# A change to a kernel

A Trainium2 kernel in raw Bass. Each change is traced through the code before it is run; then its result is given, and at the end why.

## The inputs

From the reference program:

~~~python
D_MODEL = 2048
BATCH = 1
SEQ = 256
DEPTH = 1
DEC_BATCH = 8
DEC_SEQ = 4
PAST_LEN = 256
PAGE_SIZE = 128
GDN_HEADS = 8
GDN_DK = 128
GDN_DV = 128
GDN_CONV = 4
GDN_CHUNK = 64
GDN_QK_W = GDN_HEADS * GDN_DK
GDN_V_W = GDN_HEADS * GDN_DV
DSA_HEADS = 8
DSA_KV_HEADS = 2
DSA_HEAD_DIM = 128
IDX_HEADS = 8
IDX_DIM = 64
IDX_SCALE = IDX_HEADS ** -0.5 * IDX_DIM ** -0.5
DSA_TOPK = 256
Q_BLOCK = 128
ROPE_THETA = 500000.0
ROPE_FRACTION = 4
D_FF = 5632
FFN_CONV = 3
NORM_EPS = 1e-6
kernel_name = "hybrid_gdn_dsa_convffn_decode_step"
~~~

The reference program's inputs, by name, type and shape:

~~~text
x_prompt: float32 [1, 256, 2048]
x_sample: float32 [8, 4, 2048]
c_prompt: float32 [1, 2048]
c_sample: float32 [8, 2048]
cache_k: float32 [1, 20, 128, 2, 128]
cache_v: float32 [1, 20, 128, 2, 128]
cache_idx_k: float32 [1, 20, 128, 64]
page_table: int32 [8, 2]
state_gdn: float32 [1, 8, 8, 128, 128]
state_gdn_conv: float32 [1, 8, 3, 3072]
state_ffn_conv: float32 [1, 8, 2, 11264]
w_ada: float32 [1, 2048, 12288]
b_ada: float32 [1, 12288]
g_norm1: float32 [1, 2048]
w_in: float32 [1, 2048, 10328]
w_gdn_conv: float32 [1, 4, 3072]
a_log: float32 [1, 8]
dt_bias: float32 [1, 8]
g_gdn_norm: float32 [1, 128]
w_gdn_out: float32 [1, 1024, 2048]
w_dsa_out: float32 [1, 1024, 2048]
w_o: float32 [1, 2048, 2048]
g_norm2: float32 [1, 2048]
w_up: float32 [1, 2048, 11264]
w_ffn_conv: float32 [1, 3, 11264]
b_ffn_conv: float32 [1, 11264]
w_down: float32 [1, 5632, 2048]
g_final: float32 [2048]
~~~

## The kernel

This version passes the check below. Parts that the changes do not touch are left out, as marked.

~~~python
from contextlib import ExitStack
import numpy as np
import concourse.bass as bass
from concourse import mybir
P = 128
D_MODEL, SEQ, DB, TS = 2048, 256, 8, 4
PAGE, PAST, NPOOL = 128, 256, 20
H, DK, CONV = 8, 128, 4
QH, KV, HD = 8, 2, 128
IH, ID = 8, 64
D_FF, FCONV = 5632, 3
ROPE_THETA, EPS = 500000.0, 1e-6
NS = DB * TS
N = SEQ + NS
NC = 1 + DB
NCP = NC + NC % 2
KT = D_MODEL // P
KS, CT = 4, 2
SLOT = KS * CT * P
RAW, RAW_A = 8, 4
RING, RING_A = 4, 2
QKV_T, Z_T, DSA_T = 3 * H, H, 16
FT = D_FF // P
FC = 4
NCH = FT // FC
LV = 7
# ... lines 27 to 32 left out
V_BADA = 0
V_G1 = V_BADA + 6 * KT
V_G2 = V_G1 + KT
V_GF = V_G2 + KT
# ... lines 37 to 40 left out
V_ALL = V_GN + 1
# ... lines 42 to 51 left out
def constants():
# ... lines 53 to 94 left out
    cs[:NS, PAST:] = np.where(np.arange(TS)[None, :] <= t[:, None], -NEG_TAKEN, NEG_MASK)
    c["causal_s"] = cs
# ... lines 97 to 108 stand in the diff
    ds = bass.ds
    ctx = ExitStack()
    with ctx:
        base0 = ((nc.sbuf_base + 31) // 32) * 32
        class Place:
            def __init__(self, at):
                self.at = at
            def take(self, name, shape, dt=f32):
                size = 4 * int(np.prod(shape[1:]))
                t = nc.alloc_sbuf_tensor_at(name, shape, dt, offset=self.at)
                self.at += (size + 31) // 32 * 32
                return t
        fixed = Place(base0)
        const_at = fixed.at
        consts = fixed.take("consts", [P, sum(CONST_SIZE.values())])
        cv, off = {}, 0
# ... lines 125 to 130 left out
        maskb = cv["maskb"].rearrange("p (b i) -> p b i", b=DB)
        rope = cv["rope"].rearrange("p (m n) -> p m n", m=4)
        rotm = cv["rotm"].rearrange("p (m n) -> p m n", m=2)
        causal = cv["causal"].rearrange("p (c k) -> p c k", c=2)
        causal_s, sel, eps_c, one_c = cv["causal_s"], cv["sel"], cv["eps"], cv["one"]
        vec = fixed.take("vec", [P, V_ALL])
        ada = fixed.take("ada", [P, 6 * KT, NC])
# ... lines 138 to 143 stand in the diff
        rest_a = Place(fixed.at).take("rest_a", [P, RAW_A, KS, CT * P], f32r)
        raw_a = fixed.take("raw_a", [P, RAW_A, KS, CT * P])
        hi_a = fixed.take("hi_a", [P, RING_A, KS, CT * P], f32r)
        ring_at = fixed.at
        hi_b = fixed.take("hi_b", [P, RING - RING_A, KS, CT * P], f32r)
        rest_b = Place(fixed.at).take("rest_b", [P, RAW - RAW_A, KS, CT * P], f32r)
        raw_b = fixed.take("raw_b", [P, RAW - RAW_A, KS, CT * P])
        raw = [raw_a[:, r, :, :] for r in range(RAW_A)] + [raw_b[:, r, :, :] for r in range(RAW - RAW_A)]
        rest = [rest_a[:, r, :, :] for r in range(RAW_A)] + [rest_b[:, r, :, :] for r in range(RAW - RAW_A)]
        w_hi = [hi_a[:, q, :, :] for q in range(RING_A)] + [hi_b[:, q, :, :] for q in range(RING - RING_A)]
# ... lines 154 to 160 left out
        qkv = pl.take("qkv", [P, QKV_T, N])
        z = pl.take("z", [P, Z_T, N])
        dsa_at = pl.at
        dsa = pl.take("dsa", [P, DSA_T, N])
# ... lines 165 to 279 left out
        for q_ in (pl, gq, dt_, mp, fp):
            assert q_.at <= nc.sbuf_usable_end, (q_.at, nc.sbuf_usable_end)
        bank = [ctx.enter_context(nc.psum_tensor(f"bank{i}", [P, 512], f32)) for i in range(8)]
        def sem(name):
            return ctx.enter_context(nc.semaphore(name))
        raw_in = [sem(f"raw_in{i}") for i in range(RAW)]
        raw_free = [sem(f"raw_free{i}") for i in range(RAW)]
# ... lines 287 to 293 stand in the diff
        sq_ready, sq_used, ssq_ready, rs_ready = sem("sq_ready"), sem("sq_used"), sem("ssq_ready"), sem("rs_ready")
        h_t, h_hi_ready, h_lo_ready = sem("h_t"), sem("h_hi_ready"), sem("h_lo_ready")
        conv_y, conv_used = sem("conv_y"), sem("conv_used")
        small_done = sem("small_done")
        row_dve, row_act, row_tr, row_end = sem("row_dve"), sem("row_act"), sem("row_tr"), sem("row_end")
        G = {n: sem("gdn_" + n) for n in (
            "sq ssq rowm bc nrm br qk gram kt e d t1 t1t x xs dt t kss ra rt rs u us kend qkd sa S1 ks rb sb o osq "
            "oss on sin spout ssout dve act").split()}
        X = {n: sem("dsa_" + n) for n in (
            "load rot rotd vt vtd iqm idx rel acc newk topk q rotq s m p pn pt ptm pts o on ot end outd ikn").split()}
        g_sig, mix_done = sem("g_sig"), sem("mix_done")
        x_done = sem("x_done")
        sil_done, act_ready, down_done = sem("sil_done"), sem("act_ready"), sem("down_done")
        y_ready = sem("y_ready")
        used = [0] * 4
        gbase = {}
        for name, groups, sets in (("ada1", 2 * KT // CT, 2), ("qkv", QKV_T // CT, 2), ("z", Z_T // CT, 2),
                                   ("dsa", DSA_T // CT, 2), ("small", 1, 1), ("ada2", 4 * KT // CT, 1),
                                   ("out", 4 * (KT // CT), 4), ("wo", KT // CT, 4),
                                   ("ffn", NCH * (2 * FC // CT + KT // CT), 4)):
# ... lines 314 to 316 left out
        def grp(name, sets, g, i=0, per=0):
            return g % sets, gbase[name][g % sets] + g // sets + i * (per // sets)
        stretches, uses = [], [0] * RAW
        for first, end, size in ((0, BASE["ada2"], RAW), (BASE["ada2"], BASE["out"], RAW_A), (BASE["out"], NSLOTS, RAW)):
            stretches.append((first, end, size, list(uses)))
            for s_ in range(end - first):
                uses[s_ % size] += 1
        def raw_at(name, j, i=0, per=0):
# ... lines 325 to 330 stand in the diff
        LO_DVE = BASE["qkv"] // 2
        block = ctx.enter_context(nc.Block())
        @block.sync
        def _(sp):
            def load(r, use, slot):
                sp.wait_ge(raw_free[r], use + 1)
# ... lines 337 to 358 left out
        def _(pool):
            for r in range(RAW):
                pool.sem_inc(raw_free[r], 1)
            pool.sem_inc(ring_free, RING)
            pool.sem_inc(sq_used, 2)
            pool.sem_inc(h_lo_ready, 2)
            def lo(name, j, i=0, per=0):
                r, _ = raw_at(name, j, i, per)
                q, cnt = split_at(name, j, i, per)
                pool.wait_ge(hi_ready, cnt + 1)
                nc.gpsimd.tensor_tensor(rest[r], raw[r], w_hi[q].bitcast(f32), ALU.subtract).then_inc(lo_ready, 1)
            def h_rest(base):
                with pool.Fori(0, KT // 2) as i:
                    for s_ in range(2):
                        pool.wait_ge(h_hi_ready, i * 2 + base + s_ + 1)
# ... lines 374 to 382 left out
            nc.gpsimd.tensor_tensor(cact[:, :, 1, :], c_f[:, :, :], cact[:, :, 0, :].bitcast(f32), ALU.subtract).then_inc(c_ready, 1)
# ... lines 384 to 395 left out
        def _(act):
            A_ = nc.scalar.activation
            act.sem_inc(conv_used, 2)
            for g_ in range(4):
                act.sem_inc(grp_free[g_], 1)
# ... lines 401 to 403 left out
            act.dma_start(vec[:, :], A["vec"]).then_inc(const_in, 16)
            act.dma_start(heads_v[:, :], A["heads_v"]).then_inc(const_in, 16)
            act.dma_start(ptab[:, :], A["ptab"]).then_inc(X["load"], 16)
            def hi(name, j, i=0, per=0):
                r, use = raw_at(name, j, i, per)
                q, cnt = split_at(name, j, i, per)
                act.wait_ge(raw_in[r], use * 16 + 16)
                act.wait_ge(ring_free, cnt + 1 + (RING - RING_A if name == "ada2" else 0))
                A_(w_hi[q], raw[r], ACT.Copy).then_inc(hi_ready, 1)
# ... lines 413 to 415 left out
            A_(cact[:, :, 0, :], c_f[:, :, :], ACT.Copy).then_inc(c_ready, 1)
            def norm_stats(n):
                with act.Fori(0, KT // 2) as i:
                    for s_ in range(2):
                        if n == 0:
                            for j in range(4):
                                hi("ada1", 4 * s_ + j, i, 8)
                        act.wait_ge(sq_used, i * 2 + n * KT + s_ + 1)
                        A_(sq[:, s_, :], x[:, ds(i * 2 + s_, 1), :].rearrange("p k n -> p (k n)"),
                           ACT.Square).then_inc(sq_ready, 1)
                act.wait_ge(ssq_ready, n + 1)
                A_(rsb[:, :], bank[7][:, 0:N], ACT.Ln, bias=eps_c, scale=1.0 / D_MODEL)
                act.drain()
                A_(rsb[:, :], rsb[:, :], ACT.Exp, scale=-0.5).then_inc(rs_ready, 1)
            def h_round(base):
                with act.Fori(0, KT // 2) as i:
                    for s_ in range(2):
                        act.wait_ge(h_t, i * 2 + base + s_ + 1)
# ... lines 434 to 450 left out
            with act.Fori(0, 5) as i:
# ... lines 452 to 454 left out
                for j in range(4):
                    hi("qkv", LA + 4 + j, i, 8)
                silu_tiles(1, i, 2)
            for j in range(4):
                hi("qkv", 40 + LA + j)
            silu_tiles(10)
            for j in range(4):
# ... lines 462 to 469 stand in the diff
                act.drain()
                act.sem_inc(grp_free[bs], 1)
# ... lines 472 to 475 left out
            with act.Fori(0, 3) as i:
# ... lines 477 to 501 left out
            with act.Fori(0, H) as h:
                A_(sqb[:, 0, :], qkv[:, ds(h, 1), :].rearrange("p k n -> p (k n)"), ACT.Square)
                A_(sqb[:, 1, :], qkv[:, ds(h + H, 1), :].rearrange("p k n -> p (k n)"), ACT.Square).then_inc(G["sq"], 1)
# ... lines 505 to 511 left out
                for m in range(3):
                    last = A_(br[:, m, :], bank[4 + m][:, 0:N], ACT.Copy)
                last.then_inc(G["br"], 1)
# ... lines 515 to 517 left out
                for l in range(1, LV):
                    act.wait_ge(G["x"], h * (LV - 1) + l)
# ... lines 520 to 546 left out
            with ExitStack() as rs_:
                act.wait_ge(X["load"], 16)
                for b in range(DB):
                    for g in range(PAST // PAGE):
# ... lines 551 to 555 left out
                        act.dma_start(v_c[:, b, g, :],
                                      A["cv"][ds(pid, 1), :, :].rearrange("s p n -> (s p) n")).then_inc(X["load"], 16)
            act.wait_ge(X["rotd"], 7)
            act.dma_start(O["k"], dsa[:, QH:QH + KV, :].rearrange("p k n -> p (k n)")).then_inc(out_done, 16)
            act.dma_start(O["v"], dsa[:, QH + KV:QH + 2 * KV, :].rearrange("p k n -> p (k n)")).then_inc(out_done, 16)
# ... lines 561 to 567 left out
            for n in range(3 * IH):
                act.wait_ge(X["idx"], n + 1)
# ... lines 570 to 577 left out
            with act.Fori(0, QH) as h:
# ... lines 579 to 585 left out
                hi("ada2", 8 * H + 2, h, 8)
                hi("ada2", 8 * H + 3, h, 8)
                act.wait_ge(X["pt"], h + 1)
                A_(p_t[:, :, :].rearrange("p c n -> p (c n)"), bank[5][:, 0:3 * P], ACT.Copy).then_inc(X["pts"], 1)
# ... lines 590 to 597 stand in the diff
                last.then_inc(g_sig, 1)
                act.wait_ge(g_sig, (i * 2 + g0) * 2 + which + 1)
                act.sem_inc(grp_free[bs], 1)
# ... lines 601 to 604 left out
            def out_body(i, hold=0):
                for g0 in range(2):
                    for j in range(4):
                        hi("out", LA + 12 * g0 + j, i, 24)
                    gate_tiles(0, i, g0)
                    for j in range(4, 8):
                        hi("out", LA + 12 * g0 + j, i, 24)
                    gate_tiles(1, i, g0)
                    for j in range(8, 12):
# ... lines 614 to 621 stand in the diff
                    hi("wo", LA + j, i, 8)
            for j in range(24 + LA, 32):
                hi("wo", j)
# ... lines 625 to 628 left out
            def ffn_silu(c0, q0, i):
                for c in range(CT):
                    t = i * FC + c0 + c
                    act.wait_ge(conv_y, QKV_T + i * FC + c0 + c + 1)
                    A_(fsil[:, c, :], fy[:, c, :], ACT.Silu,
                       bias=vec[:, ds(t + V_BF, 1)]).then_inc(sil_done, 1)
# ... lines 635 to 655 left out
            act.wait_ge(down_done, NCH * KT)
# ... lines 657 to 660 left out
        def _(dve):
# ... lines 662 to 688 stand in the diff
                g_b = vec[:, gcol:gcol + KT].unsqueeze(2).to_broadcast([P, KT, NC])
                STT(amul[:, :, :], ada[:, (3 * sub + 1) * KT:(3 * sub + 2) * KT, :], 1.0, g_b, ALU.add, ALU.mult)
                dve.drain()
                dve.wait_ge(rs_ready, n + 1)
                with dve.Fori(0, KT // 2) as i:
# ... lines 694 to 705 left out
                    for s_ in range(2):
                        k = i * 2 + s_
                        sh = row(ada[:, ds(k + 3 * sub * KT, 1), :])
                        T_(hf[:, s_, SEQ:].rearrange("p (t b) -> p t b", b=DB), ht[:, s_, SEQ:].rearrange("p (t b) -> p t b", b=DB),
                           sh[:, 1:NC].unsqueeze(1).to_broadcast([P, TS, DB]), ALU.add).then_inc(h_t, 1)
# ... lines 711 to 715 left out
            def conv(psum, c, src, y, st, tile, tap0, taps, hist, ntile, keep):
# ... lines 717 to 719 left out
                for w_ in range(taps):
# ... lines 721 to 723 left out
                    if w_ == 0:
                        S_(y[:, c, 0:SEQ], sp_, wc, None, ALU.mult)
                        S_(y[:, c, SEQ:], ss_, wc, None, ALU.mult)
                        CP(row(keep[:, ds(tile, 1), :]), src[:, c, SEQ:SEQ + taps - 1])
                    else:
                        STT(y[:, c, 0:SEQ], sp_, wc, y[:, c, 0:SEQ], ALU.mult, ALU.add)
                        last = STT(y[:, c, SEQ:], ss_, wc, y[:, c, SEQ:], ALU.mult, ALU.add)
                    if w_ < taps - 1:
                        dve.drain()
# ... lines 733 to 740 stand in the diff
                        conv(bank[2 * bs + c], c, cin, cy, cst, t, V_WC, CONV, HI_S, QKV_T, cpt).then_inc(conv_y, 1)
                    dve.drain()
# ... lines 743 to 756 stand in the diff
            CP(sm_iw[:, :], bank[1][64:64 + H, 0:N])
            dve.drain()
            dve.sem_inc(grp_free[bs], 1)
            dve.sem_inc(small_done, 1)
            dve.wait_ge(row_act, 1)
            STT(sm_t[:, 1, :], sm_t[:, 0, :], 0.0, sm_a[:, :], ALU.max, ALU.add)
# ... lines 763 to 777 left out
            for c in range(2):
                S_(rows[:, 3, c * P:(c + 1) * P], rows[:, 0, c * P:(c + 1) * P], rows[:, 0, (c + 1) * P - 1:(c + 1) * P], None, ALU.subtract)
            T_(rows[:, 3, SEQ:].rearrange("p (t b) -> p t b", b=DB), rows[:, 0, SEQ:].rearrange("p (t b) -> p t b", b=DB),
               rows[:, 0, N - DB:N].unsqueeze(1).to_broadcast([H, TS, DB]), ALU.subtract).then_inc(row_dve, 1)
            dve.wait_ge(row_tr, 1)
            for t_, bk in ((gc_t, 2), (ke_t, 3)):
# ... lines 784 to 793 stand in the diff
                dve.wait_ge(G["nrm"], h + 1)
# ... lines 795 to 797 left out
                for c in range(2):
                    S_(e_p[:, c, :], br[:, 0, c * P:(c + 1) * P], gc_t[:, c, ds(h, 1)], 0.0, ALU.subtract, ALU.min)
# ... lines 800 to 843 left out
                for c in range(2):
                    T_(bt_p[:, :, c, :], at_p[:, c, :].unsqueeze(1).to_broadcast([P, LV - 1, P]), lev[:, 1:LV, :], ALU.mult)
                T_(bt_s[:, :], at_s[:, :], smask[0:NS, 2, :], ALU.mult)
                dve.wait_ge(G["t1t"], h + 1)
                CP(tt[:, 2:4, :].rearrange("p c n -> p (c n)"), bank[3][:, 0:2 * P])
                CP(tt_s[:, 1, :], bank[3][0:NS, 2 * P:2 * P + NS])
                dve.drain()
# ... lines 851 to 857 stand in the diff
                    T_(tv, tv, bank[5][:, 0:w_ * P], ALU.subtract)
                    if l == 1:
# ... lines 860 to 865 stand in the diff
                dve.sem_inc(G["S1"], 1)
                T_(st_out[:, :, :], st_in[:, :, :], br[:, 2, N - DB:N].unsqueeze(2).to_broadcast([P, DB, P]), ALU.mult)
# ... lines 868 to 875 left out
                for m, bk in enumerate((5, 7)):
                    so = st_out[:, 4 * m:4 * m + 4, :].rearrange("p b n -> p (b n)")
                    T_(so, so, bank[bk][:, :], ALU.add)
                dve.wait_ge(G["sb"], h + 1)
                STT(st_p[:, :], st_p[:, :], br[:, 2, SEQ - 1:SEQ], bank[3][:, 0:P], ALU.mult, ALU.add)
                CP(o_b[:, 0:SEQ], bank[2][:, 0:SEQ])
# ... lines 882 to 888 stand in the diff
                T_(o_b[:, :], o_b[:, :], row(z[:, ds(h, 1), :]), ALU.mult)
                dve.drain()
                CP(row(og_hi[:, ds(h, 1), :]), o_b[:, :])
# ... lines 892 to 897 stand in the diff
            turned = [(dsa[:, QH + m, :], 0) for m in range(KV)] + [(dsa[:, 12 + m, :], 1) for m in range(4)] + [(ikk[:, :], 1)]
# ... lines 899 to 934 left out
            sets = [(sc_p[:, 0, :], wk_p[:, 0, :], top8[:, 0, :]), (sc_p[:, 1, :], wk_p[:, 1, :], top8[:, 1, :]),
# ... lines 936 to 963 left out
            with dve.Fori(0, QH) as h:
# ... lines 965 to 996 left out
                CP(pn_t[0:NS, :], bank[6][0:NS, 2 * NS:3 * NS])
# ... lines 998 to 1000 left out
                for c in range(2):
                    S_(o_n[:, c, :], bank[7][:, c * P:(c + 1) * P], stat[:, 3, c:c + 1], None, ALU.mult)
# ... lines 1003 to 1023 stand in the diff
                        dve.sem_inc(grp_free[bs], 1)
                    for c in range(CT):
                        T_(mt[:, c, :], mt[:, c, :], sg[:, 1, c, :], ALU.add)
                    dve.drain()
                    for c in range(CT):
                        CP(row(mix[:, ds(i * 4 + 2 * g0 + c, 1), :]), mt[:, c, :])
# ... lines 1030 to 1035 left out
            def residual(psum, t, gate_tile, tmp):
                xt, gt = row(x[:, ds(t, 1), :]), row(ada[:, ds(gate_tile, 1), :])
                STT(xt[:, 0:SEQ], psum[:, 0:SEQ], gt[:, 0:1], xt[:, 0:SEQ], ALU.mult, ALU.add)
                T_(tmp.rearrange("p (t b) -> p t b", b=DB), psum[:, SEQ:N].rearrange("p (t b) -> p t b", b=DB),
                   gt[:, 1:NC].unsqueeze(1).to_broadcast([P, TS, DB]), ALU.mult)
                dve.drain()
                return T_(xt[:, SEQ:], xt[:, SEQ:], tmp, ALU.add)
# ... lines 1043 to 1050 stand in the diff
                    dve.drain()
                    dve.sem_inc(grp_free[bs], 1)
            scale_shift(1, 1)
            dve.drain()
# ... lines 1055 to 1062 stand in the diff
                    dve.drain()
# ... lines 1064 to 1071 stand in the diff
                    conv(bank[2 * bs + c], c, fin, fy, fst, t + FT, V_WF, FCONV, HI_F, 2 * FT, fpt)
                    dve.drain()
                    STT(act_f[:, c, :], fy[:, c, :], vec[:, ds(t + FT + V_BF, 1)], fsil[:, c, :], ALU.add, ALU.mult)
                dve.drain()
                dve.sem_inc(grp_free[bs], 1)
# ... lines 1077 to 1079 left out
                CP(ah, act_f[:, :, :])
                dve.drain()
                T_(al, act_f[:, :, :], ah.bitcast(f32), ALU.subtract)
                dve.drain()
# ... lines 1084 to 1091 stand in the diff
                        dve.sem_inc(down_done, 1)
                    dve.sem_inc(grp_free[bs], 1)
# ... lines 1094 to 1105 left out
            with dve.Fori(0, KT // 2) as i:
                for s_ in range(2):
                    k = i * 2 + s_
                    xt = row(x[:, ds(k, 1), :])
                    last = STT(xt, xt, vec[:, ds(k + V_GF, 1)], rsb[:, :], ALU.mult, ALU.mult)
# ... lines 1111 to 1113 left out
        def _(pe):
            MM = nc.tensor.matmul
            row = lambda a: a.rearrange("p k n -> p (k n)")
            def tr(out, in_, n):
                return nc.tensor.transpose(out, in_, ident[0:n, 0:n])
            def wait_rest(name, j, i, per):
                _, cnt = split_at(name, j, i, per)
                if name != "ada1":
                    pe.wait_ge(lo_ready, cnt + (1 - LO_DVE))
                elif j % 2 == 0:
# ... lines 1124 to 1154 stand in the diff
                pe.wait_ge(hi_ready, cnt + 1)
                for k in range(KS):
                    for c in range(CT):
                        w_ = w_hi[q][:, k, c * P:(c + 1) * P]
                        MM(banks[c][:, 0:N], w_, hi_of(k), start=(first and k == 0), stop=False)
                        ins = MM(banks[c][:, 0:N], w_, lo_of(k), start=False, stop=False)
                wait_rest(name, j, i, per)
                for k in range(KS):
                    for c in range(CT):
                        ins = MM(banks[c][:, 0:N], rest[r][:, k, c * P:(c + 1) * P], hi_of(k),
                                 start=False, stop=(last_ and k == KS - 1))
                        if k == 0 and c == 0:
                            ins.then_inc(ring_free, 1)
                ins.then_inc(raw_free[r], 1)
            def group(name, sets, g, j0, nslots, hi_t, lo_t, i=0, per_g=0, per_j=0, k0=0):
                bs, cnt = grp(name, sets, g, i, per_g)
                banks = (bank[2 * bs], bank[2 * bs + 1])
                pe.wait_ge(grp_free[bs], cnt + 1)
# ... lines 1173 to 1181 stand in the diff
                MM(bank[7][:, 0:N], ones, sq[:, s_ % 2, :], start=(s_ == 0), stop=(s_ == KT - 1)).then_inc(sq_used, 1)
            def norm_sum_all(n):
                for s_ in range(KT if n else 0):
                    norm_part(n, s_)
                pe.wait_ge(sq_used, (n + 1) * KT + 2)
                pe.sem_inc(ssq_ready, 1)
# ... lines 1188 to 1200 stand in the diff
            with pe.Fori(0, 6) as i:
                for g in range(2):
                    group("qkv", 2, g, 4 * g, 4, hh, hl, i, 2, 8)
            with pe.Fori(0, 2) as i:
# ... lines 1205 to 1209 left out
            group("small", 1, 0, 0, 4, hh, hl)
# ... lines 1211 to 1214 left out
                    ins = tr(bank[bk][0:w_, c * H:(c + 1) * H], rows[:, m, c * P:c * P + w_], H)
# ... lines 1216 to 1222 stand in the diff
                MM(bank[3][:, 0:N], ones, sqb[:, 1, :], start=True, stop=True).then_inc(G["ssq"], 1)
# ... lines 1224 to 1247 left out
                for l in range(1, LV):
                    pe.wait_ge(G["t"], h * LV + l)
                    for c in range(2):
                        if l == 1 and c == 1:
                            MM(bank[4][0:NS, 2 * P:2 * P + NS], bt_s[:, :], tt_s[:, 1, :], start=True, stop=True)
# ... lines 1253 to 1258 stand in the diff
                            MM(bank[6][0:NS, 0:NS], x_s[:, :], tt_s[:, 0, :], start=True, stop=True)
                        ins = MM(bank[5][:, c * P:(c + 1) * P], x_p[:, c, :], tt[:, c, :], start=True, stop=True)
                    if l < LV - 1:
# ... lines 1262 to 1264 left out
                pe.wait_ge(G["t"], h * LV + LV)
# ... lines 1266 to 1288 left out
                MM(bank[3][:, 0:P], kend[:, 1, :], u_p[:, :], start=True, stop=True).then_inc(G["sb"], 1)
# ... lines 1290 to 1295 stand in the diff
                if n >= 2:
                    pe.wait_ge(X["rotd"], n - 1)
                MM(bank[2 + n % 2][:, 0:N], rotm[:, kind, :], t_, start=True, stop=True).then_inc(X["rot"], 1)
            for c in range(2):
                for m in range(KV):
                    tr(bank[4][:, (c * KV + m) * P:(c * KV + m + 1) * P], dsa[:, QH + KV + m, c * P:(c + 1) * P], P)
# ... lines 1302 to 1308 left out
            for n in range(3 * IH):
# ... lines 1310 to 1321 left out
                ins.then_inc(X["idx"], 1)
# ... lines 1323 to 1329 stand in the diff
                kt_h = row(dsa[:, ds(kv + QH, 1), :])
                MM(bank[3][:, 0:P], q_r[:, 0:P], kt_h[:, 0:P], start=True, stop=True)
                MM(bank[3][:, P:P + SEQ], q_r[:, P:2 * P], kt_h[:, 0:SEQ], start=True, stop=True)
                for b in range(DB):
                    ins = MM(bank[4][0:NS, 0:L_S], q_m[:, b, :], row(kt_c[:, b, ds(kv, 1), :]), start=(b == 0), stop=(b == DB - 1))
# ... lines 1335 to 1352 left out
                for g in range(2):
                    for b in range(DB):
# ... lines 1355 to 1368 stand in the diff
            with pe.Fori(0, 4) as i:
                for g0 in range(2):
                    j = 12 * g0
                    group("out", 4, 4 * g0, j, 4, hh, hl, i, 8, 24)
                    group("out", 4, 4 * g0 + 1, j + 4, 4, hh, hl, i, 8, 24)
                    group("out", 4, 4 * g0 + 2, j + 8, 2, oh, ol, i, 8, 24)
# ... lines 1375 to 1410 left out
def kernel(**inputs):
    import concourse.bacc as bacc
    from concourse.bass_utils import run_bass_kernel_spmd
    I = {k: np.asarray(v) for k, v in inputs.items()}
# ... lines 1415 to 1418 left out
    small = np.concatenate([ik_w, ik_w, pad(a_w, 32), pad(b_w, 32), pad(iw_w, 64)], 1)
# ... lines 1420 to 1432 left out
    for i in range(NCH):
        g0, v0 = up[2 * i], up[FT // 2 + 2 * i]
# ... lines 1435 to 1494 left out
~~~

## The check

Each version is built for the chip and then run in the instruction-level simulator with its race detector on. The run must end, and the outputs must be finite and agree with the reference within bounds. A version can fail by a data race, a semaphore race, a deadlock, NaN or inf, wrong values, a read of memory that it has not written, or a refusal by the build. The simulator fills memory that was never written with NaN and refuses most reads of bytes that still belong to an earlier tile. The race detector takes semaphore waits and drains, with what follows from them, as order. Queue order serves between TensorE's matmuls and transposes, except in the row-tile case below; on another engine it does not order a compute instruction's write after an earlier compute instruction's read, whatever the distance. It also counts as data races, when nothing orders them, two engines on one PSUM bank and 32-partition quadrant, reads included; two matmuls from different row tiles of one tiling mode into one bank and quadrant; and two Pool instructions in which different Q7 cores both read or both write the same 16 partitions, the cores being counted from each operand's start partition. A wait on an engine's compute instruction covers its earlier compute instructions. Most reads of SBUF or PSUM bytes last written under another tensor's name are refused, padding included.

## Change 1, to the kernel above

~~~diff
--- before.py
+++ after.py
@@ -97,12 +97,14 @@
     sel = np.zeros((P, H), f)
     sel[:H] = np.eye(H)
     c["sel"] = sel
+    c["fold"] = np.zeros((P, NCP), f)
+    c["fold"][:2 * NCP] = np.concatenate([np.eye(NCP)] * 2)
     c["eps"] = np.full((P, 1), EPS, f)
     c["one"] = np.ones((P, 1), f)
     return c
 CONST_SIZE = {"ident": P, "ones": P, "incl": P, "lev": LV * P, "smask": 4 * NS, "maskb": DB * NS,
               "bcol": DB, "rope": 4 * N, "rotm": 2 * P, "causal": 2 * SEQ, "causal_s": L_S,
-              "sel": H, "eps": 1, "one": 1}
+              "sel": H, "fold": NCP, "eps": 1, "one": 1}
 def decoder_step(nc, A, O):
     f32, f32r, i32 = mybir.dt.float32, mybir.dt.float32r, mybir.dt.int32
     ALU, ACT, AX = mybir.AluOpType, mybir.ActivationFunctionType, mybir.AxisListType
@@ -138,6 +140,7 @@
         cact = fixed.take("cact", [P, KT, 2, NCP], f32r)
         ptab = fixed.take("ptab", [1, DB * (PAST // PAGE)], i32)
         heads_v = fixed.take("heads_v", [H, 2])
+        cond_t = Place(fixed.at).take("cond_t", [2 * NCP, CT * P])
         rsb = fixed.take("rsb", [P, N])
         h_hi = fixed.take("h_hi", [P, KT, N], f32r)
         h_lo = fixed.take("h_lo", [P, KT, N], f32r)
@@ -287,7 +290,8 @@
         hi_ready = sem("hi_ready")
         lo_ready, lo_dve = sem("lo_ready"), sem("lo_dve")
         ring_free = sem("ring_free")
-        grp_ready = [sem(f"grp_ready{i}") for i in range(4)]
+        cond_cp = sem("cond_cp")
+        cond_done = sem("cond_done")
         grp_free = [sem(f"grp_free{i}") for i in range(4)]
         const_in, x_in, x_back, out_done = sem("const_in"), sem("x_in"), sem("x_back"), sem("out_done")
         c_ready = sem("c_ready")
@@ -325,6 +329,17 @@
             s_ = BASE[name] + j
             first, _, size, before = next(t for t in stretches if t[0] <= s_ < t[1])
             return (s_ - first) % size, before[(s_ - first) % size] + (s_ - first) // size + i * (per // size)
+        def wait_group(eng, name, g, i=0, per=0):
+            if name == "out":
+                j, per_j = 12 * (g // 4) + (3, 7, 9, 11)[g % 4], 3 * per
+            elif name == "ffn":
+                n, m = divmod(g - 4, 12)
+                j = 4 * g + 3 if g < 4 else 16 + 24 * n + (m if n == NCH - 1 else (3, 7, 8, 9, 10, 11, 12, 13, 14, 15, 19, 23)[m])
+                per_j = 2 * per
+            else:
+                j, per_j = 4 * g + 3, 4 * per
+            r, use = raw_at(name, j, i, per_j)
+            eng.wait_ge(raw_free[r], use + 2)
         def split_at(name, j, i=0, per=0):
             s_ = BASE[name] + j
             return s_ % (RING_A if BASE["ada2"] <= s_ < BASE["out"] else RING), s_ + i * per
@@ -462,8 +477,8 @@
                 hi("qkv", 44 + LA + j)
             silu_tiles(11)
             def z_tiles(g, i=0, per=0):
-                bs, cnt = grp("z", 2, g, i, per)
-                act.wait_ge(grp_ready[bs], cnt + 1)
+                bs, _ = grp("z", 2, g)
+                wait_group(act, "z", g, i, per)
                 for c in range(CT):
                     t = i * (per * CT) + g * CT + c
                     A_(z[:, ds(t, 1), :].rearrange("p k n -> p (k n)"), bank[2 * bs + c][:, 0:N], ACT.Silu)
@@ -590,8 +605,8 @@
                 for j in range(4, 8):
                     hi("ada2", 8 * H + j, h, 8)
             def gate_tiles(which, i, g0):
-                bs, cnt = grp("out", 4, 4 * g0 + which, i, 8)
-                act.wait_ge(grp_ready[bs], cnt + 1)
+                bs, _ = grp("out", 4, 4 * g0 + which)
+                wait_group(act, "out", 4 * g0 + which, i, 8)
                 act.wait_ge(mix_done, i * 2 + g0 + 1)
                 for c in range(CT):
                     last = A_(sg[:, which, c, :], bank[2 * bs + c][:, 0:N], ACT.Sigmoid)
@@ -614,8 +629,8 @@
                         hi("out", LA + 12 * g0 + j, i, 24)
             with act.Fori(0, 4) as i:
                 out_body(i)
-            bs, cnt = grp("out", 4, 4 * (KT // CT) - 1)
-            act.wait_ge(grp_ready[bs], cnt + 1)
+            bs, _ = grp("out", 4, 4 * (KT // CT) - 1)
+            wait_group(act, "out", 4 * (KT // CT) - 1)
             act.dma_start(x[:, :, :].rearrange("p k n -> p (k n)"), A["x"]).then_inc(x_back, 16)
             with act.Fori(0, 3) as i:
                 for j in range(8):
@@ -662,27 +677,34 @@
             V = nc.vector
             T_, S_, STT, CP = V.tensor_tensor, V.tensor_scalar, V.scalar_tensor_tensor, V.tensor_copy
             row = lambda a: a.rearrange("p k n -> p (k n)")
-            def cond(base, tiles):
-                for c in range(CT):
-                    S_(row(ada[:, ds(tiles + c, 1), :]), bank[base + c][:, NCP:NCP + NC], vec[:, ds(tiles + c + V_BADA, 1)], None, ALU.add)
-                dve.drain()
-                for c in range(CT):
-                    a_ = row(ada[:, ds(tiles + c, 1), :])
-                    last = T_(a_, bank[base + c][:, 0:NC], a_, ALU.add)
-                return last
+            def cond_copy(name, g, sets, i=0, per=0):
+                wait_group(dve, name, g, i, per)
+                CP(cond_t[:, :], bank[2 * (g % sets)][0:2 * NCP, 0:CT * P]).then_inc(cond_cp, 1)
+            def cond_bias(name, g, sets, i=0, per=0):
+                n0 = g + (2 * KT // CT if name == "ada2" else 0)
+                dve.wait_ge(cond_done, i * per + (n0 + 1))
+                t = i * (per * CT) + n0 * CT
+                T_(ada[:, ds(t, CT), :], bank[2 * (g % sets) + 1][:, 0:CT * NCP].rearrange("p (c n) -> p c n", c=CT)[:, :, 0:NC],
+                   vec[:, ds(t + V_BADA, CT)].unsqueeze(2).to_broadcast([P, CT, NC]), ALU.add).then_inc(grp_free[g % sets], 1)
             dve.sem_inc(mix_done, 1)
             dve.wait_ge(x_in, 32)
             dve.wait_ge(const_in, 48)
-            with dve.Fori(0, KT // CT) as i:
-                for g in range(2):
+            def ada1_pair(first, i=0):
+                for g in (first, first + 1):
                     for j in (4 * g + 1, 4 * g + 3):
                         r, _ = raw_at("ada1", j, i, 8)
                         q, n = split_at("ada1", j, i, 8)
                         dve.wait_ge(hi_ready, n + 1)
                         T_(rest[r], raw[r], w_hi[q].bitcast(f32), ALU.subtract).then_inc(lo_dve, 1)
-                    bs, cnt = grp("ada1", 2, g, i, 2)
-                    dve.wait_ge(grp_ready[bs], cnt + 1)
-                    cond(2 * bs, (i * 2 + g) * CT).then_inc(grp_free[bs], 1)
+                        if j % 4 == 1 and g > 0:
+                            cond_bias("ada1", g - 1, 2, i, 2)
+                    cond_copy("ada1", g, 2, i, 2)
+            dve.sem_inc(cond_cp, 2)
+            ada1_pair(0)
+            with dve.Fori(0, KT // CT - 2) as i:
+                ada1_pair(2, i)
+            ada1_pair(KT - 2)
+            cond_bias("ada1", KT - 1, 2)
             dve.drain()
             def scale_shift(n, sub):
                 gcol = V_G1 if n == 0 else V_G2
@@ -733,8 +755,8 @@
                 return last
             with dve.Fori(0, 6) as i:
                 for g in range(2):
-                    bs, cnt = grp("qkv", 2, g, i, 2)
-                    dve.wait_ge(grp_ready[bs], cnt + 1)
+                    bs, _ = grp("qkv", 2, g)
+                    wait_group(dve, "qkv", g, i, 2)
                     for c in range(CT):
                         t = i * 4 + 2 * g + c
                         dve.wait_ge(conv_used, t + 1)
@@ -743,14 +765,14 @@
                     dve.sem_inc(grp_free[bs], 1)
             with dve.Fori(0, 4) as i:
                 for g in range(2):
-                    bs, cnt = grp("dsa", 2, g, i, 2)
-                    dve.wait_ge(grp_ready[bs], cnt + 1)
+                    bs, _ = grp("dsa", 2, g)
+                    wait_group(dve, "dsa", g, i, 2)
                     for c in range(CT):
                         last = CP(row(dsa[:, ds(i * 4 + 2 * g + c, 1), :]), bank[2 * bs + c][:, 0:N])
                     dve.drain()
                     dve.sem_inc(grp_free[bs], 1)
-            bs, cnt = grp("small", 1, 0)
-            dve.wait_ge(grp_ready[bs], cnt + 1)
+            bs, _ = grp("small", 1, 0)
+            wait_group(dve, "small", 0)
             CP(ikk[:, :], bank[0][:, 0:N])
             CP(sm_a[:, :], bank[1][0:H, 0:N])
             CP(sm_b[:, :], bank[1][32:32 + H, 0:N])
@@ -784,10 +806,6 @@
                 CP(t_[:, 0:2, :].rearrange("p c h -> p (c h)"), bank[bk][:, 0:2 * H])
                 CP(t_[0:NS, 2, :], bank[bk][0:NS, 2 * H:3 * H])
             dve.drain()
-            def ada2(n, it):
-                bs, cnt = grp("ada2", 1, n, it, 2)
-                dve.wait_ge(grp_ready[bs], cnt + 1)
-                cond(0, 2 * KT + (it * 2 + n) * CT).then_inc(grp_free[bs], 1)
             with dve.Fori(0, H) as h:
                 q_h, k_h, v_h = (row(qkv[:, ds(h + m * H, 1), :]) for m in range(3))
                 S_(rows_m[:, :, :], rows[:, 0:3, :], sel[0:H, ds(h, 1)], None, ALU.mult).then_inc(G["rowm"], 1)
@@ -851,7 +869,7 @@
                 dve.sem_inc(G["t"], 1)
                 for l in range(1, LV):
                     if l == 5:
-                        ada2(0, h)
+                        cond_copy("ada2", 0, 1, h, 2)
                     dve.wait_ge(G["dt"], h * (LV - 1) + l)
                     w_ = 4 if l < LV - 1 else 2
                     tv = tt[:, 0:w_, :].rearrange("p c n -> p (c n)")
@@ -860,6 +878,7 @@
                         T_(tt_s[:, 0, :], tt_s[:, 0, :], bank[6][0:NS, 0:NS], ALU.subtract)
                     dve.drain()
                     dve.sem_inc(G["t"], 1)
+                cond_bias("ada2", 0, 1, h, 2)
                 dve.wait_ge(G["sa"], h + 1)
                 CP(st_p[:, :], bank[3][:, 0:P])
                 dve.drain()
@@ -882,7 +901,7 @@
                 T_(o_b[:, SEQ:], bank[2][:, SEQ:N], o_add[:, :], ALU.add)
                 dve.drain()
                 dve.sem_inc(G["o"], 1)
-                ada2(1, h)
+                cond_copy("ada2", 1, 1, h, 2)
                 dve.wait_ge(G["on"], h + 1)
                 STT(o_b[:, :], o_b[:, :], vec[:, V_GN:V_GN + 1], nrm[:, 0, :], ALU.mult, ALU.mult)
                 dve.drain()
@@ -892,6 +911,7 @@
                 dve.drain()
                 T_(row(og_lo[:, ds(h, 1), :]), o_b[:, :], row(og_hi[:, ds(h, 1), :]).bitcast(f32), ALU.subtract)
                 dve.drain()
+                cond_bias("ada2", 1, 1, h, 2)
                 dve.wait_ge(G["spout"], h * 16 + 16)
                 dve.wait_ge(G["ssout"], h * 16 + 16)
                 dve.sem_inc(G["dve"], 1)
@@ -1003,21 +1023,23 @@
                 S_(o_ns[:, :], bank[2][0:NS, 0:P], stat[0:NS, 3, 2:3], None, ALU.mult)
                 dve.drain()
                 dve.sem_inc(X["on"], 1)
-                ada2(0, h + H)
+                cond_copy("ada2", 2 * H, 1, h, 2)
                 dve.wait_ge(X["ot"], h + 1)
                 CP(row(do_hi[:, ds(h, 1), :]), bank[3][:, 0:N])
                 dve.drain()
                 T_(row(do_lo[:, ds(h, 1), :]), bank[3][:, 0:N], row(do_hi[:, ds(h, 1), :]).bitcast(f32), ALU.subtract)
                 dve.drain()
-                ada2(1, h + H)
+                cond_bias("ada2", 2 * H, 1, h, 2)
+                cond_copy("ada2", 2 * H + 1, 1, h, 2)
+                cond_bias("ada2", 2 * H + 1, 1, h, 2)
                 dve.sem_inc(X["end"], 1)
             dve.wait_ge(out_done, 16 * 5)
             with dve.Fori(0, 4) as i:
                 for g0 in range(2):
                     for which in range(2):
-                        bs, cnt = grp("out", 4, 4 * g0 + 2 + which, i, 8)
+                        bs, _ = grp("out", 4, 4 * g0 + 2 + which)
                         dve.wait_ge(g_sig, (i * 2 + g0) * 2 + which + 1)
-                        dve.wait_ge(grp_ready[bs], cnt + 1)
+                        wait_group(dve, "out", 4 * g0 + 2 + which, i, 8)
                         for c in range(CT):
                             T_(mt[:, c, :] if which == 0 else sg[:, 1, c, :], bank[2 * bs + c][:, 0:N], sg[:, which, c, :], ALU.mult)
                         dve.drain()
@@ -1043,8 +1065,8 @@
             dve.wait_ge(x_back, 16)
             with dve.Fori(0, 2) as i:
                 for g in range(4):
-                    bs, cnt = grp("wo", 4, g, i, 4)
-                    dve.wait_ge(grp_ready[bs], cnt + 1)
+                    bs, _ = grp("wo", 4, g)
+                    wait_group(dve, "wo", g, i, 4)
                     for c in range(CT):
                         t = i * 8 + 2 * g + c
                         residual(bank[2 * bs + c], t, t + 2 * KT, mt[:, c, 0:NS]).then_inc(x_done, 1)
@@ -1055,8 +1077,8 @@
             V.memset(fin[:, :, 0:FCONV - 1], 0.0)
             dve.wait_ge(const_in, 80)
             def ffn_gate(g, idx, half, i, per):
-                bs, cnt = grp("ffn", 4, g, idx, per)
-                dve.wait_ge(grp_ready[bs], cnt + 1)
+                bs, _ = grp("ffn", 4, g)
+                wait_group(dve, "ffn", g, idx, per)
                 for c in range(CT):
                     t = i * FC + 2 * half + c
                     conv(bank[2 * bs + c], c, fin, fy, fst, t, V_WF, FCONV, HI_F, 2 * FT, fpt)
@@ -1064,8 +1086,8 @@
                     dve.sem_inc(conv_y, 1)
                 dve.sem_inc(grp_free[bs], 1)
             def ffn_val(g, idx, half, i, per):
-                bs, cnt = grp("ffn", 4, g, idx, per)
-                dve.wait_ge(grp_ready[bs], cnt + 1)
+                bs, _ = grp("ffn", 4, g)
+                wait_group(dve, "ffn", g, idx, per)
                 for c in range(CT):
                     t = i * FC + 2 * half + c
                     dve.wait_ge(sil_done, t + 1)
@@ -1084,8 +1106,8 @@
                 dve.sem_inc(act_ready, 1)
             def ffn_down(g, idx, per):
                 for m in range(KT // CT):
-                    bs, cnt = grp("ffn", 4, g + m, idx, per)
-                    dve.wait_ge(grp_ready[bs], cnt + 1)
+                    bs, _ = grp("ffn", 4, g + m)
+                    wait_group(dve, "ffn", g + m, idx, per)
                     for c in range(CT):
                         residual(bank[2 * bs + c], 2 * m + c, 2 * m + c + 5 * KT, dtmp[:, :])
                         dve.drain()
@@ -1124,31 +1146,34 @@
                     pe.wait_ge(lo_ready, i * (per // 2) + (j // 2 + 1))
                 else:
                     pe.wait_ge(lo_dve, i * (per // 2) + (j // 2 + 1))
-            def cond(name, g, j0, sets, i=0, per_g=0, per_j=0, only=None):
-                bs, cnt = grp(name, sets, g, i, per_g)
-                if only is None or only == 0:
-                    pe.wait_ge(grp_free[bs], cnt + 1)
-                for s_ in range(KT // KS) if only is None else (only,):
-                    j = j0 + s_
-                    r, use = raw_at(name, j, i, per_j)
-                    q, n = split_at(name, j, i, per_j)
-                    pe.wait_ge(hi_ready, n + 1)
-                    for k in range(KS):
-                        for c in range(CT):
-                            last = MM(bank[2 * bs + c][:, 0:2 * NCP], w_hi[q][:, k, c * P:(c + 1) * P],
-                                      cact[:, s_ * KS + k, :, :].rearrange("p m n -> p (m n)"),
-                                      start=(s_ == 0 and k == 0), stop=False)
-                    wait_rest(name, j, i, per_j)
-                    for k in range(KS):
-                        for c in range(CT):
-                            last = MM(bank[2 * bs + c][:, 0:NCP], rest[r][:, k, c * P:(c + 1) * P],
-                                      cact[:, s_ * KS + k, 0, :], start=False, stop=(s_ * KS + k == KT - 1))
-                            if k == 0 and c == 0:
-                                last.then_inc(ring_free, 1)
-                    last.then_inc(raw_free[r], 1)
-                    if s_ == KT // KS - 1:
-                        pe.wait_ge(raw_free[r], use + 2)
-                        pe.sem_inc(grp_ready[bs], 1)
+            def cond(name, g, sets, s_, i=0, per=0):
+                j = 4 * g + s_
+                if s_ == 0:
+                    n0 = g + (2 * KT // CT if name == "ada2" else 0)
+                    pe.wait_ge(cond_cp, i * per + (n0 + 3 - sets))
+                r, _ = raw_at(name, j, i, 4 * per)
+                q, n = split_at(name, j, i, 4 * per)
+                out = bank[2 * (g % sets)]
+                pe.wait_ge(hi_ready, n + 1)
+                for k in range(KS):
+                    MM(out[0:2 * NCP, 0:CT * P], cact[:, s_ * KS + k, :, :].rearrange("p m n -> p (m n)"), w_hi[q][:, k, :],
+                       start=(s_ == 0 and k == 0), stop=False)
+                wait_rest(name, j, i, 4 * per)
+                for k in range(KS):
+                    last = MM(out[0:NCP, 0:CT * P], cact[:, s_ * KS + k, 0, :], rest[r][:, k, :],
+                              start=False, stop=(s_ * KS + k == KT - 1))
+                    if k == 0:
+                        last.then_inc(ring_free, 1)
+                last.then_inc(raw_free[r], 1)
+            def turn(name, g, sets, i=0, per=0):
+                n0 = g + (2 * KT // CT if name == "ada2" else 0)
+                bs, cnt = grp(name, sets, g, i, per)
+                pe.wait_ge(cond_cp, i * per + (n0 + 3))
+                pe.wait_ge(grp_free[bs], cnt + 1)
+                for c in range(CT):
+                    last = MM(bank[2 * bs + 1][:, c * NCP:(c + 1) * NCP], cond_t[:, c * P:(c + 1) * P],
+                              cv["fold"][0:2 * NCP, :], start=True, stop=True)
+                last.then_inc(cond_done, 1)
             def slot(name, j, hi_of, lo_of, banks, first, last_, i=0, per=0):
                 r, _ = raw_at(name, j, i, per)
                 q, cnt = split_at(name, j, i, per)
@@ -1173,9 +1198,6 @@
                 for s_ in range(nslots):
                     slot(name, j0 + s_, lambda k: hi_t(s_ * KS + k), lambda k: lo_t(s_ * KS + k), banks,
                          s_ == 0, s_ == nslots - 1, i, per_j)
-                r, use = raw_at(name, j0 + nslots - 1, i, per_j)
-                pe.wait_ge(raw_free[r], use + 2)
-                pe.sem_inc(grp_ready[bs], 1)
             hh, hl = (lambda k: h_hi[:, k, :]), (lambda k: h_lo[:, k, :])
             def norm_part(n, s_, i=0):
                 pe.wait_ge(sq_ready, 2 * i + (n * KT + s_ + 1))
@@ -1188,13 +1210,17 @@
             pe.wait_ge(const_in, 48)
             pe.wait_ge(c_ready, 2)
             def ada1_pair(first, i=0):
-                for g in range(2):
-                    cond("ada1", first + g, 4 * (first + g), 2, i, 2, 8)
-                    norm_part(0, first + g, i)
+                for g in (first, first + 1):
+                    for s_ in range(KT // KS):
+                        cond("ada1", g, 2, s_, i, 2)
+                        if s_ == 1 and g > 0:
+                            turn("ada1", g - 1, 2, i, 2)
+                    norm_part(0, g, i)
             ada1_pair(0)
             with pe.Fori(0, KT // CT - 2) as i:
                 ada1_pair(2, i)
             ada1_pair(KT - 2)
+            turn("ada1", KT - 1, 2)
             norm_sum_all(0)
             pe.wait_ge(h_lo_ready, KT + 2)
             pe.wait_ge(h_hi_ready, KT)
@@ -1216,7 +1242,7 @@
             ins.then_inc(row_tr, 1)
             with pe.Fori(0, H) as h:
                 def fill(n):
-                    cond("ada2", n // 4, 4 * (n // 4), 1, h, 2, 8, only=n % 4)
+                    cond("ada2", n // 4, 1, n % 4, h, 2)
                 pe.wait_ge(G["rowm"], h + 1)
                 pe.wait_ge(G["sq"], h + 1)
                 MM(bank[2][:, 0:N], ones, sqb[:, 0, :], start=True, stop=True)
@@ -1253,6 +1279,8 @@
                         ins = MM(bank[4][:, c * P:(c + 1) * P], bt_p[:, l - 1, c, :], tt[:, 2 + c, :], start=True, stop=True)
                     ins.then_inc(G["x"], 1)
                     fill(l - 1)
+                    if l == LV - 1:
+                        turn("ada2", 0, 1, h, 2)
                     pe.wait_ge(G["xs"], h * (LV - 1) + l)
                     for c in range(2):
                         if l == 1 and c == 1:
@@ -1290,6 +1318,7 @@
                 fill(7)
                 pe.wait_ge(G["osq"], h + 1)
                 MM(bank[7][:, 0:N], ones, sqb[:, 0, :], start=True, stop=True).then_inc(G["oss"], 1)
+                turn("ada2", 1, 1, h, 2)
                 pe.wait_ge(G["dve"], h + 1)
             turned = [(dsa[:, QH + m, :], 0) for m in range(KV)] + [(dsa[:, 12 + m, :], 1) for m in range(4)] + [(ikk[:, :], 1)]
             for n, (t_, kind) in enumerate(turned):
@@ -1323,7 +1352,7 @@
             pe.wait_ge(X["rel"], 3 * IH)
             with pe.Fori(0, QH) as h:
                 def fill(n):
-                    cond("ada2", 2 * H + n // 4, 8 * H + 4 * (n // 4), 1, h, 2, 8, only=n % 4)
+                    cond("ada2", 2 * H + n // 4, 1, n % 4, h, 2)
                 kv = (h >> 2).with_bounds(min_val=0, max_val=KV - 1)
                 MM(bank[2][:, 0:N], rotm[:, 0, :], row(dsa[:, ds(h, 1), :]), start=True, stop=True).then_inc(X["rotq"], 1)
                 pe.wait_ge(X["q"], h + 1)
@@ -1355,14 +1384,16 @@
                         MM(bank[2][0:NS, 0:P], p_tm[:, g, b, :], v_c[:, b, g, ds(kv * HD, HD)], start=(g == 0 and b == 0), stop=False)
                 MM(bank[2][0:NS, 0:P], pn_t[:, :], vtok_s[:, ds(kv * HD, HD)], start=False, stop=True).then_inc(X["o"], 1)
                 fill(3)
-                fill(4)
                 pe.wait_ge(X["on"], h + 1)
                 for c in range(2):
                     tr(bank[3][:, c * P:(c + 1) * P], o_n[:, c, :], P)
                 tr(bank[3][:, SEQ:N], o_ns[:, :], NS).then_inc(X["ot"], 1)
+                fill(4)
+                turn("ada2", 2 * H, 1, h, 2)
                 fill(5)
                 fill(6)
                 fill(7)
+                turn("ada2", 2 * H + 1, 1, h, 2)
                 pe.wait_ge(X["end"], h + 1)
             oh, ol = (lambda k: og_hi[:, k, :]), (lambda k: og_lo[:, k, :])
             dh, dl = (lambda k: do_hi[:, k, :]), (lambda k: do_lo[:, k, :])
~~~

### Trace

1. The diff, hunk by hunk:
 - Constants gain `fold` [P, NCP], two stacked 10x10 identities in partitions 0..19.
 - `cond_t` [20, 256] is placed at `fixed.at` without advancing it; `rsb` is taken next.
 - `grp_ready` goes; `cond_cp` and `cond_done` come.
 - `wait_group` is added: it waits on `raw_free[r]` at `use + 2`.
 - ACT's z, gate and last `out` waits use it.
 - DVE's `cond` splits into `cond_copy` and `cond_bias`; ada1 is software-pipelined by one group.
 - DVE's qkv, dsa, small, out, wo and ffn waits change form.
 - The `ada2` calls in both head loops are split.
 - PE's `cond` swaps its operands and `turn` is added; `group` loses its closing wait and increment.
 - PE calls are re-placed; `fill(4)` moves behind `X["ot"]` in the DSA loop.

2. `fold`: NC = 9 and NCP = 10, so it adds 40 bytes per partition. Rows 0..9 and 10..19 both hold identity, so `cond_t.T @ fold` adds row n to row n + 10. Those rows are the high and low halves of `cact`, flattened as m*10+n. The product is each tile turned to [128, 10]. The values are right.

3. Is the new `cond` legal? Stationary `cact` is 128x20, moving `w_hi[q][:, k, :]` is 128x256, and the output is 20 partitions by 1024 bytes, within one bank. The rest product goes to rows 0..9 only, over bits already set by the first product. Both operands are f32r. `turn` uses f32 on f32 with K = 20, writing columns 0..9 and 10..19 of bank 2*bs+1. The second `start=True` clears bits but not data, per the Trainium skill's PSUM page, and neither product accumulates later. Legal.

4. `wait_group` counts. qkv g = 0, i: j = 3, per_j = 8, matching `group("qkv", 2, g, 4 * g, 4, ..., 2, 8)`. `out`: offsets 3, 7, 9, 11 and per_j 24 match slots 0..3, 4..7 and 8..9 of the printed calls. wo per 4 gives 16. ada2 g = 16, per 2: j = 67, per_j 8, as `8 * H + 3`. The pool's initial 1 plus one per use makes `use + 2` the completion of that very slot, on its last matmul, which covers earlier ones. ffn's table (16 gate/value slots, then 24 per chunk) agrees in total; its PE calls are left out, so the interleave rests on unprinted lines.

5. Does ada1 deadlock? `dve.sem_inc(cond_cp, 2)` gives 2.
 - g = 0: PE waits cond_cp >= 0+3-2 = 1 and runs slots 0..3. DVE makes the rests for 1 and 3, then copies: cond_cp 3.
 - g = 1: PE waits 2, runs s0 and s1 (rest 5 comes before the bias on DVE), then `turn(0)` waits 3. DVE's bias waits cond_done 1.
 - Middle, i = 3, g = 2: n0 is 2, PE waits 3*2+3 = 9, so seven copies, those of groups 0..6. Group 8 reuses bank 0, last copied for group 6. Good.
 - g = 15: PE waits 16; `turn(15)` waits 18 = 2 + 16 copies.
 No cycle. DVE's copy g follows bias g-1, which waits for turn g-1, so `cond_t` is not overwritten by DVE during a PE read.

6. Does ada2's first `cond` enter bank 0 too early, now that it does not wait on `grp_free`? n0 = 16 waits cond_cp 18, already met. But before it PE waits G["rowm"] >= 1, issued by DVE after the small reads of banks 0 and 1 and a drain. Closed.

7. Head loops. GDN h: `fill(3)` at l = 4 ends group 0; DVE copies at l = 5. `fill(4)` waits 17+2 = 19, the 17th copy. `turn("ada2", 0)` is issued at l = 6 before PE waits xs, and DVE's bias follows its l loop. `fill(7)` precedes the osq wait; the second copy follows G["o"]; the turn precedes PE's wait on G["dve"]. DSA: copy 2H follows X["on"], PE issues `fill(4)` after ot, and both turns precede X["end"]. Tiles: n0 = 32 at g = 16, t = 64 to 95. No cycle in the printed lines.

8. Who else owns `cond_t`'s bytes? `Place(fixed.at).take("cond_t", [2 * NCP, CT * P])` spans 1024 bytes from the same offset at which `rsb` begins; `rsb` is 4*288 = 1152 bytes. So `cond_t` lies wholly inside `rsb`, partitions 0..19. `rsb` is first written by ACT in `norm_stats(0)`: `act.wait_ge(ssq_ready, n + 1)`, then `A_(rsb[:, :], bank[7][:, 0:N], ACT.Ln, ...)`. Is the last PE read of `cond_t` ordered before this write?

9. PE's tail: `ada1_pair(KT - 2)` ends with `norm_part(0, 15)`, whose matmul increments sq_used. Then comes `turn("ada1", KT - 1, 2)`: two matmuls reading `cond_t`, the last one incrementing `cond_done` to 16. Then `norm_sum_all(0)`: its loop is empty for n = 0, then `pe.wait_ge(sq_used, 18)` and `pe.sem_inc(ssq_ready, 1)`. sq_used is 2 from the pool plus 16 from norm parts, thus 18 at the completion of `norm_part(0, 15)`. That matmul stands before the turn, so the wait says nothing about the turn's two matmuls.

10. Does the bare `sem_inc` cover them? The Trainium skill's PSUM page says a sequencer-only increment fires once prior instructions are dispatched, not complete, and is no completion signal. Nothing drains PE between. The only signal of the turn is `cond_done`, and its only waiter is DVE's `cond_bias`; ACT never waits on that or on anything DVE does afterwards before the Ln. ACT's earlier waits (sq_used, ring_free, raw_in) concern instructions ahead of the turn. So the ACT write of `rsb` and the PE read of `cond_t` for group 15 are unordered. Before the change, the corresponding last matmul read `cact` and weights, never `rsb`.

11. Other pairs on these bytes: DVE's copy 15 reaches ACT through cond_cp, PE's wait and ssq_ready, so it is ordered. In ada2, DVE writes `cond_t` after its own `rsb` reads in `scale_shift(0, 0)`, with drains between. The last ada2 turn is waited through cond_done before X["end"], long before the second norm. Only the ada1 tail is open.

12. Weighing: operands, counts, banks and head-loop order hold up on the printed lines. One fault stands: the final ada1 `turn` reads bytes that ACT's Ln may overwrite, with no edge on any schedule. A detector should report it before any value difference matters. The forecast is a data race on the SBUF bytes shared by `cond_t` and `rsb`.

Verdict before the run: it fails with a data race (chance of passing: 8 in 100).

### Result

The version failed with a data race.

~~~text
RaceCondition: Single-core race (core 0)
WRITE(rsb_56) without proper synchronization with prior op READ(cond_t_55) which is PE instruction #559, but this WRITE is only synchronized with PE instructions through #558.
Prior Instruction I-5427 :  PE Matmult wait:S[grp_free1]>=8 out=[dt.float32@bank3_set:[[512, 128], [1, 10]]] in=[dt.float32@consts_49_set+3860:[[3872, 20], [1, 10]], dt.float32@cond_t_55_set:[[256, 20], [1, 128]]] start_tensor_calc=True stop_tensor_calc=True tile_size=(32, 128) tile_position=(0, 0) 
Current Instruction I-764 : ACT Activation wait:S[ssq_ready]>=1 out=[dt.float32@rsb_56_set:[[288, 128], [1, 288]]] in=[dt.float32@bank7_set:[[512, 128], [1, 288]], dt.float32@consts_49_set+3870:[[3872, 128], [1, 1]], 0.00048828125, 0] func=ActivationFunctionType.Ln 
Prior Instruction Traceback:
  File 
~~~

## Trying a fix

Steps 8 to 10 found it: the read of `cond_t_55`, PE #559, is the last `turn`'s first product; ACT's Ln write of `rsb_56` is ordered only through #558. PE must wait for `cond_done` 16 before `ssq_ready`. Later turns are already waited through `X["end"]`.

~~~diff
--- before.py
+++ after.py
@@ -1222,4 +1222,5 @@
             ada1_pair(KT - 2)
             turn("ada1", KT - 1, 2)
+            pe.wait_ge(cond_done, KT)
             norm_sum_all(0)
             pe.wait_ge(h_lo_ready, KT + 2)
~~~

The 16 ada1 turns give `cond_done` exactly KT, so the wait covers both products before `ssq_ready` lets ACT write `rsb`. It waits only on PE's own turns, hence no cycle, and the next increment comes after it on PE. The residual risk is a hidden second fault: the unprinted ffn order behind `wait_group`, or unwritten padding in `cact`. Neither looks likely. Chance of passing: 84 in 100.

The patched version passed the check.

The run confirms the cause and the wait on PE for this check; the patched version was not run on a chip. The patch cures the fault, since 16 increments cover both products of the last `turn`. It keeps the whole change and gives up only PE going on to `norm_sum_all(0)` before that `turn` completes. ACT could wait instead, just before its first Ln. The forecast's two residual risks, which rested on unprinted lines, did not show.

## Why change 1 failed

The deciding rule is on the Trainium skill's PSUM page: a bare sequencer increment follows dispatch, not completion. Before the change nothing had to protect these lines, because PE's last ada1 matmuls did not read `rsb`'s bytes. The repair waits on an increment attached to the `turn`'s last matmul. A chip could be harmed: the Ln may overwrite `cond_t` while it is being read, spoiling `ada` tiles 30 and 31 (not run).

The trace in hindsight. The forecast was right, by the real cause. Steps 8 to 10 decided it.

Recounted, these hold: `cond` for group 8 waits for 9, `turn` 15 for 18, the first ada2 `cond` for 18, and the ada2 tiles of the DSA loop run from 64 to 95.

Step 4 left the ffn order on unprinted PE calls. The patched version keeps that table and passes, which settles it for this check. The pass also bears out steps 5 to 7 and step 11's "Only the ada1 tail is open". Step 10's claim about ACT's other waits partly rested on left-out lines; the message agrees with it.

To carry over. When a scratch tile is laid over a buffer that another engine writes later, find what shows that the scratch tile's last reader has completed: an increment carried by it or by a later instruction of its engine that covers it, or one behind a drain. Then check that the writer waits on it, directly or through another engine's wait. A bare increment issued after that reader, with no such wait or drain between them, does not show that the reader has completed.
